# A change to a kernel

A Trainium2 kernel in raw Bass. Each change is traced through the code before it is run; then its result is given, and at the end why.

## The inputs

From the reference program:

~~~python
D_MODEL = 2048
BATCH = 1
SEQ = 256
DEPTH = 1
DEC_BATCH = 8
DEC_SEQ = 8
PAST_LEN = 256
PAGE_SIZE = 128
F32 = jnp.float32
N_META = 16
RMS_EPS = 1e-6
M_H = 4
M_DK = 128
M_DV = 256
M_CHUNK = 64
F_BIAS_INIT = 3.0
A_H = 8
A_DH = 128
IDX_H = 16
IDX_D = 64
TOPK_MAX = 256
Q_BLOCK = 128
REL_BUCKETS = 32
REL_MAX_DIST = 128
PEER_H = 8
PEER_DQ = 256
N_KEYS = 128
N_EXPERTS = N_KEYS * N_KEYS
PEER_TOPK = 16
PEER_BLOCK = 128
IN_SPLITS = (M_H * M_DK, M_H * M_DK, M_H * M_DV, M_H * M_DV, M_H, M_H,
             A_H * A_DH, A_H * A_DH, A_H * A_DH, IDX_H * IDX_D, IDX_D, IDX_H)
P_IN = sum(IN_SPLITS)
MIX = M_H * M_DV + A_H * A_DH
kernel_name = 'mlstm_dsa_peer_hybrid_step'
_drawn_inputs = setup_inputs
def setup_inputs(seed: int = 0) -> dict:
    key = jax.random.key(seed)
    ks = jax.random.split(key, 24)
    n_pages = PAST_LEN // PAGE_SIZE
    n_used = DEC_BATCH * n_pages
    n_pool = n_used + max(1, n_used // 4)
    def nrm(k, shape, s):
        return jax.random.normal(k, shape, F32) * s
    page_table = jax.random.permutation(ks[8], n_pool)[:n_used].reshape(DEC_BATCH, n_pages).astype(jnp.int32)
    return {
        'x_prompt': nrm(ks[0], (BATCH, SEQ, D_MODEL), 1.0),
        'x_sample': nrm(ks[1], (DEC_BATCH, DEC_SEQ, D_MODEL), 1.0),
        'cache_k': nrm(ks[2], (DEPTH, n_pool, PAGE_SIZE, A_H, A_DH), 1.0),
        'cache_v': nrm(ks[3], (DEPTH, n_pool, PAGE_SIZE, A_H, A_DH), 1.0),
        'cache_kidx': nrm(ks[4], (DEPTH, n_pool, PAGE_SIZE, IDX_D), 1.0),
        'state_C': nrm(ks[5], (DEPTH, DEC_BATCH, M_H, M_DK, M_DV), 0.1),
        'state_n': nrm(ks[6], (DEPTH, DEC_BATCH, M_H, M_DK), 0.1),
        'state_m': nrm(ks[7], (DEPTH, DEC_BATCH, M_H), 1.0),
        'page_table': page_table,
        'meta_tokens': nrm(ks[9], (N_META, D_MODEL), 1.0),
        'rel_bias': nrm(ks[10], (REL_BUCKETS, A_H), 0.5),
        'final_norm_g': 1.0 + nrm(ks[11], (D_MODEL,), 0.02),
        'norm1_g': 1.0 + nrm(ks[12], (DEPTH, D_MODEL), 0.02),
        'w_in': nrm(ks[13], (DEPTH, D_MODEL, P_IN), D_MODEL ** -0.5),
        'b_i': nrm(ks[14], (DEPTH, M_H), 0.1),
        'b_f': F_BIAS_INIT + nrm(ks[15], (DEPTH, M_H), 0.1),
        'mh_norm_g': 1.0 + nrm(ks[16], (DEPTH, M_H * M_DV), 0.02),
        'w_out': nrm(ks[17], (DEPTH, MIX, D_MODEL), MIX ** -0.5),
        'norm2_g': 1.0 + nrm(ks[18], (DEPTH, D_MODEL), 0.02),
        'peer_wq': nrm(ks[19], (DEPTH, D_MODEL, PEER_H * PEER_DQ), D_MODEL ** -0.5),
        'peer_k1': nrm(ks[20], (DEPTH, PEER_H, N_KEYS, PEER_DQ // 2), (PEER_DQ // 2) ** -0.5),
        'peer_k2': nrm(ks[21], (DEPTH, PEER_H, N_KEYS, PEER_DQ // 2), (PEER_DQ // 2) ** -0.5),
        'peer_u': nrm(ks[22], (DEPTH, N_EXPERTS, D_MODEL), D_MODEL ** -0.5),
        'peer_v': nrm(ks[23], (DEPTH, N_EXPERTS, D_MODEL), PEER_H ** -0.5),
    }
def setup_inputs(seed=0):
    import zlib
    import numpy as np
    out = dict(_drawn_inputs(seed))
    spreads = {}
    factors = {'final_norm_g': 8.423, 'b_f': 8.0, 'mh_norm_g': 3.107, 'norm2_g': 3.274}
    for name, (base, spread) in spreads.items():
        noise = np.random.default_rng([zlib.crc32(name.encode()), seed]).standard_normal(out[name].shape)
        drawn = base * np.exp(spread * noise) if base else spread * noise
        out[name] = __import__('jax').numpy.asarray(drawn.astype(out[name].dtype))
    for name, factor in factors.items():
        out[name] = (out[name] * factor).astype(out[name].dtype)
    return out
~~~

## The kernel

This version passes the check below. Parts that the changes do not touch are left out, as marked.

~~~python
from contextlib import ExitStack
import numpy as np
import concourse.bass as bass
from concourse import mybir
ALU = mybir.AluOpType
ACT = mybir.ActivationFunctionType
F32 = mybir.dt.float32
I32 = mybir.dt.int32
U32 = mybir.dt.uint32
FR = mybir.dt.float32r
AX_X = mybir.AxisListType.X
P = 128
D = 2048
KC = D // P
META, SEQ, SB, ST = 16, 256, 8, 8
TP = META + SEQ
TS = SB * ST
T = TP + TS
N = SEQ + TS
MH, DK, DV = 4, 128, 256
AH, DH = 8, 128
IH, ID = 16, 64
TOPK_P = 64
PAST, PAGE = 256, 128
TOPK_S = (PAST + ST) // 4
KS = PAST + ST
QW = AH * ST // 2
QG = AH // 2 * (QW + ST)
NK = 128
PH, PK = 8, 16
BUCKETS = 32
EPS = 1e-6
NEG = -1.0e30
GONE = -3.0e38
C_MQ, C_MK, C_MV, C_MO = 0, 512, 1024, 2048
C_IG, C_FG = 3072, 3076
C_AQ, C_AK, C_AV, C_IQ, C_IK, C_IW = 3080, 4104, 5128, 6152, 7176, 7240
J_MQ, J_MK, J_MV, J_MO, J_AQ, J_AK, J_AV, J_IQ = 0, 4, 8, 16, 24, 32, 40, 48
NJ = 56
TILES = NJ + 2
SLOTS = [*range(J_IQ, J_IQ + 8)]
# ... lines 42 to 44 left out
HEAD_FIRST = 18
IX_FIRST = 34
NO_META = {*range(J_MQ, J_MQ + 4), *range(J_MO, J_MO + 8), *range(J_AQ, J_AQ + 8), *range(J_IQ, J_IQ + 8)}
NAT = [(0, 128), (128, 128), (256, 16), (TP, TS)]
XTILES = [(0, 128), (128, 128), (256, 80)]
NTILES = [(0, 128), (128, 128), (256, 64)]
BTW = 400
RW = 528
NG, ND, NW, NF, NH = 4, 4, 6, 6, 4
NQ = 3
HELD = (KC - 2, KC - 1)
RING = KC - len(HELD)
SEEN = (META + P, TP)
SINCE = (0, 112, 240)
SCORE_AT = (0, 256, 400, 416)
SAMPLE_ORDER = (0, 4, 1, 5, 2, 6, 3, 7)
SAMPLE_BANK = {0: 0, 1: 0, 4: 1, 5: 1, 2: 2, 3: 2, 6: 3, 7: 3}
HD = 1024
HSTEPS = 6
POINTS_B = 2 * KC + 3 + 4 + 2 * KC + 1 + 8
LD = 256
SMALL_LOADS = 11
SM_W = (128, 80)
SM = 208
def bucket_of(rel):
    rel = np.maximum(rel, 0)
    half = BUCKETS // 2
    nf = np.maximum(rel, 1).astype(np.float32)
    scale = np.float32(np.log(128 / half))
    large = half + (np.log(nf / np.float32(half)).astype(np.float32) / scale * np.float32(BUCKETS - half)).astype(np.int32)
    return np.where(rel < half, rel, np.minimum(large, BUCKETS - 1))
def constants():
# ... lines 77 to 80 left out
    out["iota"] = np.tile(np.arange(P), (P, 1))
# ... lines 82 to 92 left out
    out["same_t"] = (p % ST)[:, None] == np.tile(np.arange(ST), SB)[None]
# ... lines 94 to 99 left out
    at, packed, col = {}, [], 0
    for name, a in out.items():
        at[name] = (col, a.shape)
# ... lines 103 to 105 left out
def plan_jobs():
# ... lines 107 to 117 left out
    jobs = [("natki",)]
    jobs += [("nat", i, q) for i in range(4) for q in range(2, 6)]
    jobs += [("bs",)]
    jobs += [("nout",)]
# ... lines 122 to 151 left out
def build(nc, a, o, consts, const_at):
    JOB, HOME, TURN = plan_jobs()
    ctx = ExitStack()
    base = 16512
    def at(name, offset, shape, dt=F32):
        return nc.alloc_sbuf_tensor_at(name, shape, dt, offset=base + offset, align_bytes=4)
    def sem(name):
        return ctx.enter_context(nc.semaphore(name))
    UV_DR = a["peer_uv"]
    ROUNDS = [PH * PK, PH * PK, PH * PK // 2]
    FIRST = [0, PH * PK, 2 * PH * PK]
    TOTAL = sum(ROUNDS)
    COLS = [P, P, TS]
    def tile_of(r):
        t = 0 if r < FIRST[1] else 1 if r < FIRST[2] else 2
        return t, r - FIRST[t]
    APART = tuple(range(3, PH * PK - 4, 4))
    def sums_by(r):
        return r + 1 - sum(1 for n in APART if n <= r)
    def row_used(eng, r):
        if r in APART:
            eng.wait_ge(S["apart_done"], APART.index(r) + 1)
        else:
            eng.wait_ge(S["acc_done"], sums_by(r))
    def rounds_by(point):
        return min(point, POINTS_B) * 3 // 2 + max(0, point - POINTS_B)
    def full_read(eng, n):
        part, k = n // KC, n % KC
        if k == KC - 1:
            take(eng, (("wo", "wq")[part], 0, 3))
        else:
            eng.wait_ge(S["wk_used"], (KC - 1) * part + k + 1)
    def raw_row(n):
        return held[HELD.index(n)] if n in HELD else wf[n % NF]
    def ring_row(part, f, k):
        return RING * f + k if part == 2 else 2 * RING + KC * f + k
    def tail_sync(sp, out):
        def full_rows(w, part, rows_=range(KC)):
            for k in rows_:
                n = KC * part + k
                if n >= NF:
                    full_read(sp, n - NF)
                sp.dma_start(raw_row(n)[:], w[P * k:P * k + P, :]).then_inc(wf_in[n % NF], 16)
# ... lines 195 to 209 left out
        def broadcast(dst, src, done):
            sp.dma_start(dst[:], bass.AP(tensor=src.tensor, offset=src.offset, ap=[[0, P], [1, D]])).then_inc(S[done], 16)
# ... lines 212 to 265 left out
        def sample_turn():
            b = open_bank(("sT2",))
            evacuated(pe, ("sO",))
            for c in range(AH // 2):
                mm = flip(b[:, c * P:(c + 1) * P], outS[:, c * DH:(c + 1) * DH], P)
            close(mm)
        def query(t, q, what):
            b = open_bank((what, t, q))
            evacuated(pe, (("wq" if what == "qt" else "qt"), t, q))
            for n in range(4):
                part = slice((4 * q + n) * P, (4 * q + n + 1) * P)
                if what == "qt":
                    mm = flip(b[:, n * P:(n + 1) * P], qqn[t][:, part], P)
                else:
                    mm = pe.matmul(b[:, n * P:(n + 1) * P], x2T[t][:, 4 * q + n, :], kT12[:, 4 * q + n, :], start=True, stop=True)
            close(mm)
        def first_query(k):
            if k == KC - 4:
                query(0, 0, "qt")
            elif k == KC - 3:
                pe.wait_ge(S["keys_in"], 16)
                query(0, 0, "pS")
            elif k == KC - 2:
                query(0, 1, "qt")
# ... lines 290 to 295 left out
                def cell(k, d):
                    n = KC * part + k
                    pe.wait_ge(S["wk_lo"], n + 1)
                    cols = slice(512 * d, 512 * d + 512)
                    pe.matmul(outs[d][:], lh[:, k, :], wfh[n % NH][:, cols], start=(k == 0), stop=False)
                    pe.matmul(outs[d][:], ll[:, k, :], wfh[n % NH][:, cols], start=False, stop=False)
                    mm = pe.matmul(outs[d][:], lh[:, k, :], wfl[n % NF][:, cols], start=False, stop=(k == KC - 1))
                    if k == KC - 1:
                        close(mm)
                    elif d == 3:
                        mm.then_inc(S["wk_used"], 1)
# ... lines 307 to 375 left out
        def beside():
            point[0] += 1
            while done[0] < rounds_by(point[0]) - 1:
                add_rows(done[0])
                done[0] += 1
# ... lines 381 to 384 left out
    def weight_high(act, n):
        act.wait_ge(wf_in[n % NF], 16 * (n // NF + 1))
        if n >= NH:
            full_read(act, n - NH)
        nc.scalar.copy(wfh[n % NH][:], raw_row(n)[:]).then_inc(S["wk_hi"], 1)
    def weight_low(dve, n):
        dve.wait_ge(S["wk_hi"], n + 1)
        nc.vector.tensor_tensor(wfl[n % NF][:], raw_row(n)[:], wfh[n % NH][:].bitcast(F32), ALU.subtract).then_inc(S["wk_lo"], 1)
    def tail_scalar(act, link):
        def exp_gate(t, h):
            act.wait_ge(S["best_done"], PH * t + h + 1)
            nc.scalar.activation(gate[t][:, h, :], gate[t][:, h, :], ACT.Exp, accum_out=gsum[t][:, h:h + 1]).then_inc(S["gate_exp"], 1)
        def row_squares(t):
            w = COLS[t]
            row_used(act, FIRST[t] + ROUNDS[t] - 1)
            for d in range(4):
                ins = nc.scalar.activation(h1[t][0:w, 512 * d:512 * d + 512], accs[t][d][0:w, :], ACT.Square, accum_out=ssq[0:w, d:d + 1])
            ins.then_inc(S["sums_sq"], 1)
        def row_root(t):
            w = COLS[t]
            act.wait_ge(S["sums_ms"], t + 1)
            nc.scalar.activation(ssq[0:w, 0:1], ssq[0:w, 0:1], ACT.Sqrt).then_inc(S["sums_rms"], 1)
# ... lines 407 to 429 left out
        def evacuate(key, dst):
            b = take(act, key)
            give(nc.scalar.copy(dst, b[:] if len(dst.shape) == 2 else b[:].rearrange("p (n w) -> p n w", n=4)), key)
        def project(g, beside):
            tiles = ((0,), (1, 2))[g]
            def squares_of(t, d):
                evacuated(act, ("wo", t, d))
                part = slice(512 * d, 512 * d + 512)
                return nc.scalar.activation(x2n[t][:, part], h1[t][:, part], ACT.Square, accum_out=nst[t][:, d:d + 1])
# ... lines 439 to 465 left out
            for t in tiles:
                for q in range(4):
                    if g:
                        evacuate(("xt", t, q), x2T[t][:, 4 * q:4 * q + 4, :])
                    else:
                        b = take(act, ("xt", 0, q))
                        nc.scalar.copy(lh[:, 4 * q:4 * q + 4, :], b[:].rearrange("p (n w) -> p n w", n=4)).then_inc(S["lhs_hi"], 1)
                    if q % 2:
                        beside()
# ... lines 475 to 505 left out
        def beside():
            point[0] += 1
            while done[0] < min(rounds_by(point[0]), TOTAL):
                one_gelu(done[0])
                done[0] += 1
            if point[0] in gate_at:
                exp_gate(*gate_at[point[0]])
# ... lines 513 to 517 left out
        row_root(2)
    def tail_pool(pool):
        take(pool, ("wq", 0, 3))
        for t in range(3):
            if t == 2:
                pool.wait_ge(S["c_rows"], 1)
            ids = expert2 if t == 2 else expert[t]
            for j in range(ROUNDS[t]):
                r = FIRST[t] + j
                if t < 2 and j % PK == 0:
                    pool.wait_ge(S["e_done"], PH * t + j // PK + 1)
                if r >= NG:
                    row_used(pool, r - NG)
                nc.gpsimd.indirect_dma_start(out=rows_in[r % NG][:], out_offset=None, in_=UV_DR,
                                             in_offset=bass.IndirectOffsetOnAxis(ap=ids[:, j:j + 1], axis=0)).then_inc(row_in[r % NG], 16)
# ... lines 533 to 535 left out
        def top_pair(tops, places, src):
            link(nc.vector.max(tops[:, 0:8], src))
            link(nc.vector.max_index(places[:, 0:8], tops[:, 0:8], src))
        def next_pair(tops, places, src):
            link(nc.vector.match_replace(src, tops[:, 0:8], src, GONE))
            link(nc.vector.max(tops[:, 8:16], src))
            link(nc.vector.max_index(places[:, 8:16], tops[:, 8:16], src))
        def key_of(n):
            link(nc.vector.tensor_tensor(equal[:], rows3(placef[:, n, :]), cols3(iota[:, 0:PK]), ALU.is_equal))
            link(nc.vector.tensor_tensor(equal[:], equal[:], cols3(bestf[:, n, :]), ALU.mult))
            link(nc.vector.tensor_reduce(slot[:, n, :], equal[:], AX_X, ALU.add))
# ... lines 547 to 570 left out
        def halves():
            dve.wait_ge(S["e_done"], PH * 3)
            dve.wait_ge(S["gate_done"], PH * 3)
            flat = gate[2][:].rearrange("p h k -> p (h k)")
            for n in range(2):
                half = slice(TS * n, TS * n + TS)
                link(nc.vector.tensor_copy(gate2[half, :], flat[half, half]))
                ins = nc.vector.tensor_copy(expert2[half, :], expert[2][half, half])
            ins.then_inc(S["c_rows"], 1)
        def row_mean(t):
            w = COLS[t]
            dve.wait_ge(S["sums_sq"], t + 1)
            link(nc.vector.tensor_reduce(yst[0:w, 0:1], ssq[0:w, 0:4], AX_X, ALU.add))
            nc.vector.tensor_scalar(ssq[0:w, 0:1], yst[0:w, 0:1], 1.0 / D, EPS, ALU.mult, ALU.add).then_inc(S["sums_ms"], 1)
        def row_out(t):
            w = COLS[t]
            dve.wait_ge(S["sums_rms"], t + 1)
            link(nc.vector.reciprocal(yst[0:w, 1:2], ssq[0:w, 0:1]))
            dve.wait_ge(S["gf_in"], 16)
            for d in range(4):
                part = slice(512 * d, 512 * d + 512)
                ins = nc.vector.scalar_tensor_tensor(h1[t][0:w, part], accs[t][d][0:w, :], yst[0:w, 1:2], gf[0:w, part], ALU.mult, ALU.mult)
                if t == 2 or d == 3:
                    ins.then_inc(S["y_done"], 1)
        def one_dot(r):
            t, j = tile_of(r)
            dve.wait_ge(row_in[r % NG], 16 * (r // NG + 1))
            u = rows_in[r % NG][:, 0:D]
            nc.vector.tensor_tensor_reduce(u, u, x2n[t][:], 1.0, 0.0, ALU.mult, ALU.add, dots[t % 2][:, j:j + 1]).then_inc(S["dot_done"], 1)
        def apart(r):
            n = APART.index(r)
            dve.wait_ge(S["weight_done"], r + 1)
            if n:
                dve.wait_ge(S["apart_done"], n)
            nc.vector.scalar_tensor_tensor(h1[0][:], rows_in[r % NG][:, D:2 * D], dots[0][:, r:r + 1], h1[0][:], ALU.mult, ALU.add).then_inc(S["apart_done"], 1)
        def row_work(r):
            t, j = tile_of(r)
            if t and j == 1:
                row_mean(t - 1)
            if t and j == 2:
                row_out(t - 1)
        def project(g, beside):
            tiles = ((0,), (1, 2))[g]
            def add_input(t, d):
                part = slice(512 * d, 512 * d + 512)
                b = take(dve, ("wo", t, d))
                give(nc.vector.tensor_tensor(h1[t][:, part], h1[t][:, part], b[:], ALU.add), ("wo", t, d))
# ... lines 618 to 662 left out
        def samples_twice():
            evacuated(dve, ("sT2",))
            link(nc.vector.tensor_tensor(ident2[:], ident[:, 0:TS], ident[:, TS:P], ALU.add))
            for n in range(2):
                ins = nc.vector.tensor_copy(mix2[:, :, TS * n:TS * n + TS], mixC[:])
            ins.then_inc(S["mix_dup"], 1)
# ... lines 669 to 701 left out
    with ctx:
# ... lines 703 to 708 left out
        PR = 29696
        CH = T * 4
        projT = at("projT", PR, [P, NJ, T])
        xnat = at("xnat", PR, [P, 3, D])
        WR = PR + NJ * CH
        wring = [at(f"wring{s}", WR + s * 16384, [P, KC, LD]) for s in range(2)]
        mixA, mixB = [at(f"mix{n}", WR + 33024 + 8192 * n, [P, KC, P]) for n in range(2)]
        mixC = at("mixC", WR + 33024 + 16384, [P, KC, TS])
        mix = (mixA, mixB, mixC)
        NR = WR + 33024 + KC * CH
# ... lines 719 to 722 left out
        xnh = at("xnh", NR + 512, [P, KC, T], FR)
        xnl = at("xnl", WR + 33024, [P, KC, T], FR)
        wh = [at(f"wh{s}", NR + 22016 + 8192 * s, [P, KC, P], FR) for s in range(2)]
        wl = [at(f"wl{s}", WR + s * 16384, [P, KC, LD], FR) for s in range(2)]
        CS = NR + 41024
        c1 = at("c1", CS, [P, const_at["bucket_hot"][0] - NC0])
        def const(name):
            c, shape = const_at[name]
            return c1[0:shape[0], c - NC0:c - NC0 + shape[1]]
# ... lines 732 to 738 left out
        LATE = PR + 42112
# ... lines 740 to 749 left out
        ccol = at("ccol", cc, [P, 4, MH])
        ecol = at("ecol", cc + 64, [P, 3, MH])
        keep = [at(f"keep{i}", 1792 + 1088 * i, [P, TP]) for i in range(2)]
        wcol = at("wcol", 3968, [P, 2, IH])
        top8 = at("top8", 4096, [P, 8])
        n0 = at("n0", cc + 240, [P, SB, MH])
        abc = at("abc", cc + 368, [P, SB])
        hst = at("hst", cc + 432, [P, 12])
        dlast = at("dlast", cc + 480, [P, 3])
        st = at("st", WR + 31632, [P, 8])
        bi = at("bi", small, [MH, 1])
        bf = at("bf", small + 4, [MH, 1])
        m0 = at("m0", small + 8, [MH, SB])
        pages = at("pages", small + 40, [1, SB * 2], I32)
        nrow = at("nrow", small + 104, [SB * MH, P])
        relb = at("relb", small + 616, [BUCKETS, AH])
        npr = at("npr", small + 648, [P, MH])
        nsa = at("nsa", small + 664, [P, SB * MH])
        nout = at("nout", WR + 33024 + 20480, [SB * MH, P])
        HQ = PR + J_AQ * CH
        gated = at("gated", HQ, [P, 3, SEQ])
        mv_nat = at("mv_nat", HQ + 3072, [P, 4, DV + 1])
        kw = at("kw", HQ + 7200, [P, 3, DK])
        mk_nat = at("mk_nat", HQ + 8736, [TS, DK])
        decayS = at("decayS", HQ + 9248, [TS, TS])
        gatedS = at("gatedS", HQ + 9504, [TS, TS])
        HK = PR + J_AK * CH
        C0 = at("C0", HK, [P, SB, DV + 1])
        cout = at("cout", HK + 8224, [P, DV])
        kwz = at("kwz", HK + 9248, [TS, SB, DK])
        qz = at("qz", HK + 13344, [P, SB, TS // 2 + ST])
        hnorm = [at(f"hnorm{s}", HK + 14624 + 1024 * s, [P, DV]) for s in range(2)]
        hnormS = at("hnormS", HK + 16672, [TS, DV])
        AV = PR + J_AV * CH
        relu = [at(f"relu{s}", AV + 6400 + s * 1088, [P, TP]) for s in range(3)]
        TS0 = NR + 32832
        natk = [at(f"natk{s}", WR + 16896 + s * 2048, [P, 512]) for s in range(2)]
        nki = at("nki", WR + 20992, [P, 4, ID])
        bt = at("bt", 8192, [P, AH, BTW])
        logit = [at(f"logit{s}", PR + 1088 * s, [P, TP]) for s in range(3)]
        probT = [at(f"probT{s}", PR + 3264 + s * 1536, [P, 3, P]) for s in range(2)]
        SI = PR + 16384
        iqz = at("iqz", WR + 24640, [P, SB, P])
        kiT = at("kiT", SI + 4096, [P, SB, KS])
        reluS = at("reluS", WR, [P, SB, KS])
        wz = at("wz", TS0, [P, SB * (TS + ST)])
        kT = [at(f"kT{s}", o_, [P, AH, KS]) for s, o_ in enumerate((NR, 113408))]
        pz = at("pz", 92672, [P, 2, AH, 2 * TS - ST])
        vpage = [at(f"vpage{s}", o_, [P, 2, AH * DH]) for s, o_ in enumerate((PR, PR + 8192, SI))]
        pzn = at("pzn", NR + 38400, [TS, AH, TS])
        newS = at("newS", NR + 40448, [AH * ST, TS])
        same8 = at("same8", NR + 40704, [TS, SB])
        qpad = at("qpad", 100352, [P, NQ, 2 * QG])
        scoreS = at("scoreS", 134752, [TS, KS])
        keepS = at("keepS", TS0 + 4352, [TS, KS])
        biasS = at("biasS", 133696, [AH * ST, KS])
        top8S = at("top8S", TS0 + 5408, [TS, 8])
        logitS = [at(f"logitS{s}", AV + 2304 + s * 1056, [AH * ST, KS]) for s in range(2)]
        stS = at("stS", AV + 4416, [AH * ST, 4])
        outS = at("outS", 8192, [P, AH * DH // 2])
        h1 = [at(f"h1_{n}", 8192 + 8192 * n, [P, D]) for n in range(3)]
        rows_in = [at(f"rows_in{n}", 32768 + 16384 * n, [P, 2 * D]) for n in range(NG)]
        diag = [at(f"diag{n}", 98304 + 512 * n, [P, P]) for n in range(ND)]
        wk = [at(f"wk{n}", 100352 + 4096 * n, [P, HD]) for n in range(NW)]
        full_at = [100352 + 8192 * n for n in range(3)] + [62464 + 8192 * n for n in range(3)]
        wf = [at(f"wf{n}", o_, [P, D]) for n, o_ in enumerate(full_at)]
        wfl = [at(f"wfl{n}", o_, [P, D], FR) for n, o_ in enumerate(full_at)]
        wfh = [at(f"wfh{n}", o_, [P, D], FR) for n, o_ in enumerate((46080, 54272, 29696, 37888))]
        held = [at(f"held{n}", o_, [P, D]) for n, o_ in enumerate((WR + 33024, 162560))]
        lh = at("lh", 16640, [P, KC, P], FR)
        ll = at("ll", 176384, [P, KC, P], FR)
        TK = 124928
        sums = at("sums", TK, [P, PK])
# ... lines 823 to 835 left out
        ident2 = at("ident2", TK + 3168, [P, TS])
        gf = at("gf", WR + 33024, [P, D])
        mix2 = at("mix2", 128512, [P, KC, P])
        x2n = [at(f"x2n{n}", 154368 + 8192 * n, [P, D]) for n in range(3)]
        x2T = [at(f"x2T{n}", o_, [P, KC, P]) for n, o_ in enumerate((178944, WR + 33024 + 8192, 128512))]
        qqn = [at(f"qqn{n}", o_, [P, D]) for n, o_ in enumerate((187136, 178944, 187136))]
        sc = [at(f"sc{n}", o_, [P, 2 * PH, NK]) for n, o_ in enumerate((187136, 178944, 187136))]
# ... lines 843 to 849 left out
        bank = [ctx.enter_context(nc.psum_tensor(f"bank{i}", [P, 512], F32)) for i in range(8)]
        accs = [bank[4:8], bank[0:4], bank[4:8]]
        rb_dram = nc.dram_tensor("rb_dram", (AH, RW), F32).ap()
        bank_free = [sem(f"bank_free{i}") for i in range(8)]
        mm_ready = sem("mm_ready")
        S = {n: sem(n) for n in (
# ... lines 856 to 870 left out
        def take(eng, key):
            eng.wait_ge(mm_ready, JOB[key] + 1)
            return bank[HOME[key]]
        def give(ins, key):
            return ins.then_inc(bank_free[HOME[key]], 1)
        def evacuated(eng, key):
            eng.wait_ge(bank_free[HOME[key]], TURN[key] + 1)
        def banks_idle(eng, key, which=range(8)):
            for b in which:
                n = sum(1 for k in JOB if HOME[k] == b and JOB[k] <= JOB[key])
                if n > 0:
                    eng.wait_ge(bank_free[b], n)
        def tile_width(n):
            return SM_W[n] if n < 2 else P
        def tile_tokens(n):
            return META if n >= 2 and SLOTS[n - 2] in NO_META else 0
        def evacuated_by(n):
            return ("proj_lo", 2 * (n // 4) + n % 4 + 1) if n % 4 < 2 else ("proj_hi", 2 * (n // 4) + n % 4 - 1)
# ... lines 889 to 894 left out
        def _(sp):
            def out(dst, src):
                outs_sent[0] += 1
                sp.dma_start(dst, src).then_inc(S["out_sent"], 16)
            def load_block(b):
                if b >= 2:
                    sp.wait_ge(S["proj_mm"], 2 * (b - 1))
                if b == 0:
                    dst, src = wring[0][:, :, 0:SM], a["w_small"].rearrange("(k p) n -> p k n", p=P)
                else:
                    j = SLOTS[2 * (b - 1)]
                    col = C_MQ + P * j if j < J_AQ else C_AQ + P * (j - J_AQ)
                    dst, src = wring[b % 2][:], a["w_in"][0].rearrange("(k p) n -> p k n", p=P)[:, :, col:col + LD]
                sp.dma_start(dst, src).then_inc(S[f"w_in{b % 2}"], 16)
# ... lines 909 to 943 left out
            def load_C(h):
                sp.dma_start(C0[:, :, 0:DV], a["state_C"][0][:, h].rearrange("b k v -> k b v")).then_inc(S["c_in"], 16)
            for b in range(5, TILES // 2):
                load_block(b)
                if b == HEAD_FIRST // 2:
                    evacuated(sp, ("bt", AH - 1))
                    load_C(0)
                h, part = divmod(b - HEAD_FIRST // 2 - 2, 2)
                if part == 0 and 0 <= h < MH:
                    for g in range(4):
                        evacuated(sp, ("sC", h, g))
                    sp.dma_start(o["C_sample"][0][:, h].rearrange("b k v -> k b v"), C0[:, :, 0:DV]).then_inc(S["c_sent"], 16)
                    sp.wait_ge(S["c_sent"], 16 * (h + 1))
                    if h + 1 < MH:
                        load_C(h + 1)
                elif part == 1 and 0 <= h < MH:
                    evacuated(sp, ("mC", h))
                    sp.dma_start(o["C_prompt"][0, 0, h], cout[:]).then_inc(S["cout_sent"], 16)
            def rows_out(name, i, c=None):
                c0_, w_ = NAT[i]
                if i < 3:
                    dst = o[f"{name}_prompt"][0, 0]
                    dst = dst.rearrange("t h d -> t (h d)") if name != "kidx" else dst
                    dst = dst[c0_:c0_ + w_]
                else:
                    dst = o[f"{name}_sample"][0].rearrange("b t h d -> (b t) (h d)") if name != "kidx" \
                        else o[f"{name}_sample"][0].rearrange("b t d -> (b t) d")
                if c is not None:
                    dst = dst[:, c:c + 512]
                return dst
            evacuated(sp, ("natki",))
            for i, (_, w_) in enumerate(NAT):
                sp.dma_start(rows_out("kidx", i), nki[0:w_, i, :]).then_inc(S["ki_sent"], 16)
            for i, (_, w_) in enumerate(NAT):
                evacuated(sp, ("nat", i, 3))
                evacuated(sp, ("nat", i, 2))
                sp.dma_start(rows_out("v", i), av_nat[0:w_, i, :]).then_inc(S["v_sent"], 16)
                for q in (4, 5):
                    evacuated(sp, ("nat", i, q))
                    sp.dma_start(rows_out("k", i, 512 * (q - 4)), natk[q % 2][0:w_, :])\
                        .then_inc(S[f"natk_sent{q % 2}"], 16)
            sp.dma_start(o["m_prompt"][0].rearrange("a h -> h a"), mrow[:, TP - 1:TP], allow_slow_non_contiguous=True).then_inc(S["m_sent"], 16)
            sp.dma_start(o["m_sample"][0].rearrange("b h -> h b"),
                         mrow[:, TP:T].rearrange("h (b t) -> h b t", t=ST)[:, :, ST - 1], allow_slow_non_contiguous=True).then_inc(S["m_sent"], 16)
            evacuated(sp, ("nout",))
            out(o["n_prompt"][0, 0], nrow[0:MH, :])
            out(o["n_sample"][0].rearrange("b h d -> (b h) d"), nout[:])
            for s in range(2):
                sp.wait_ge(S[f"natk_sent{s}"], 64)
            sp.wait_ge(S["ki_sent"], 64)
            sp.wait_ge(S["mix_done"], 3)
            sp.wait_ge(S["cout_sent"], 64)
            sp.wait_ge(S["v_sent"], 64)
            page = [sp.value_load(pages[0:1, n:n + 1], min_val=0, max_val=a["cache_v"].shape[1] - 1) for n in range(2 * SB)]
            def load_keys(b):
                for g in range(2):
                    sp.dma_start(kT[b % 2][:, :, P * g:P * g + P], a["keys_t"][page[2 * b + g]]).then_inc(S[f"k_in{b % 2}"], 16)
            def load_values(b):
                for g in range(2):
                    sp.dma_start(vpage[b % 3][:, g, :], a["cache_v"][0, page[2 * b + g]].rearrange("t h d -> t (h d)")).then_inc(S[f"v_in{b % 3}"], 16)
            for b in range(SB):
                for g in range(2):
                    sp.dma_start(kiT[:, b, P * g:P * g + P], a["kidx_t"][page[2 * b + g]]).then_inc(S["ki_in"], 16)
            sp.wait_ge(S["m_sent"], 32)
            evacuated(sp, ("bs",))
            load_keys(0)
            load_keys(1)
            evacuated(sp, ("aO", 1, AH - 1))
            for b in range(3):
                load_values(b)
            take(sp, ("sL", 0))
            load_keys(2)
            for b in range(2, SB):
                if b + 1 < SB:
                    take(sp, ("sL", b - 1))
                    load_keys(b + 1)
# ... lines 1020 to 1026 left out
        def _(pe):
            def open_bank(key):
                if TURN[key]:
                    pe.wait_ge(bank_free[HOME[key]], TURN[key])
                return bank[HOME[key]]
            def close(mm):
                mm.then_inc(mm_ready, 1)
            def flip(out_, in_, rows):
                return pe.transpose(out_, in_, ident[0:rows, 0:rows])
            def index_step(i, h):
                e = ID * (h % 2)
                t0 = META + P * i
                b = open_bank(("ix", i, h))
                close(pe.matmul(b[:, 0:SEEN[i]], projT[e:e + ID, J_IQ + h // 2, t0:t0 + P], ikT[e:e + ID, 0:SEEN[i]], start=True, stop=True))
# ... lines 1041 to 1100 left out
            def head_states(h):
                pe.wait_ge(S["kwz_done"], h + 1)
                for n, q in enumerate(SAMPLE_ORDER):
                    g = SAMPLE_BANK[q]
                    rows_ = slice(TS // 2 * (q // 4), TS // 2 * (q // 4) + TS // 2)
                    b = open_bank(("sC", h, g)) if q % 2 == 0 else bank[HOME["sC", h, g]]
                    mm = pe.matmul(b[:, DV * (q % 2):DV * (q % 2) + DV], kwz[rows_, q, :], mv_nat[rows_, 3, 0:DV], start=True, stop=True)
                    if q % 2:
                        close(mm)
# ... lines 1110 to 1181 left out
            for i, (c, w) in enumerate(NAT):
                for q, j in ((2, J_AV), (3, J_AV + 4), (4, J_AK), (5, J_AK + 4)):
                    b = open_bank(("nat", i, q))
                    for n in range(4):
                        mm = flip(b[0:w, n * P:(n + 1) * P], projT[:, j + n, c:c + w], P)
# ... lines 1187 to 1232 left out
            def head_tokens(h):
                return heads_out[TS * (h % 2):TS * (h % 2) + TS, DH * (h // 2):DH * (h // 2) + DH]
# ... lines 1235 to 1276 left out
        def _(act):
            steps = [0]
            def link(ins):
                steps[0] += 1
                ins.then_inc(S["act_step"], 1)
                act.wait_ge(S["act_step"], steps[0])
            def row_square(i):
                w = XTILES[i][1]
                act.wait_ge(S[f"x_in{i}"], (32, 16, 32)[i])
                nc.scalar.activation(squares[0:w, :], xnat[0:w, i, :], ACT.Square, accum_out=rms1[0:w, i:i + 1]).then_inc(S["square"], 1)
                act.wait_ge(S["mean_done"], i + 1)
                nc.scalar.activation(rms1[0:w, i:i + 1], rms1[0:w, i:i + 1], ACT.Sqrt).then_inc(S["rms_done"], 1)
            def token_high(i):
                c, w = XTILES[i]
                for q in range(4):
                    b = take(act, ("x", i, q))
                    nc.scalar.copy(xnh[:, 4 * q:4 * q + 4, c:c + w], b[:, 0:4 * w].rearrange("p (n w) -> p n w", n=4)).then_inc(S["xnh_done"], 1)
            def high(n):
                b, w = n // 2, tile_width(n)
                if n % 2 == 0:
                    act.wait_ge(S[f"w_in{b % 2}"], 16 * (b // 2 + 1))
                if n >= 2:
                    act.wait_ge(S["proj_mm"], n - 1)
                nc.scalar.copy(wh[n % 2][:, :, 0:w], wring[b % 2][:, :, P * (n % 2):P * (n % 2) + w]).then_inc(S["w_hi"], 1)
            def tile_out(n):
                act.wait_ge(S["proj_mm"], n + 1)
                t0 = tile_tokens(n)
                if n == 0:
                    ins = nc.scalar.copy(ikT[:], bank[0][:, 0:T])
                elif n == 1:
                    ins = nc.scalar.mul(iwT[:], bank[1][64:64 + IH, 0:T], scale_i)
                else:
                    ins = nc.scalar.copy(projT[:, SLOTS[n - 2], t0:T], bank[n % 4][:, t0:T])
                ins.then_inc(S["proj_lo"], 1)
            def index_relu(i, h):
                k = i * IH + h
                if k >= 3:
                    act.wait_ge(S["relu_used"], k - 2)
                b = take(act, ("ix", i, h))
                give(nc.scalar.activation(relu[k % 3][:, 0:SEEN[i]], b[:, 0:SEEN[i]], ACT.Relu), ("ix", i, h))
            def head_decay(h):
                for f in range(2):
                    b = take(act, ("nV", h, f))
                    nc.scalar.copy(mv_nat[:, 0:2, P * f:P * f + P], b[:, 0:2 * P].rearrange("p (j e) -> p j e", j=2))
                    nc.scalar.copy(mv_nat[0:META, 2, P * f:P * f + P], b[0:META, 2 * P:3 * P])
                    give(nc.scalar.copy(mv_nat[0:TS, 3, P * f:P * f + P], b[0:TS, 3 * P:4 * P]), ("nV", h, f))
                act.wait_ge(S["decay_raw"], 2 * h + 1)
                for j in range(3):
# ... lines 1325 to 1353 left out
            token_high(0)
            row_square(2)
            token_high(1)
            token_high(2)
            for n in range(TILES + 2):
                if n < TILES:
                    high(n)
                if n >= 2 and (n - 2) % 4 < 2:
                    tile_out(n - 2)
                if IX_FIRST < n <= IX_FIRST + IH:
                    for k in (2 * (n - 1 - IX_FIRST), 2 * (n - 1 - IX_FIRST) + 1):
                        index_relu(*divmod(k, IH))
                if n == 4:
                    act.wait_ge(S["gates"], 1)
                    link(nc.scalar.activation(tmp[:], tmp[:], ACT.Exp, scale=-1.0))
                    nc.scalar.activation(tmp[:], tmp[:], ACT.Ln, bias=1.0).then_inc(S["gates_ln"], 1)
                elif n == 9:
                    act.wait_ge(S["rows_done"], 1)
                    nc.scalar.activation(erow[:], mrow[:], ACT.Exp, scale=-1.0)
                    nc.scalar.activation(wrow[:, TP:T], wrow[:, TP:T], ACT.Exp).then_inc(S["rows_exp"], 1)
                elif HEAD_FIRST < n <= HEAD_FIRST + 4 * MH and (n - HEAD_FIRST) % 4 == 1:
                    if n == HEAD_FIRST + 1:
                        act.wait_ge(S["head_zero"], 1)
                    head_decay((n - HEAD_FIRST - 1) // 4)
                elif HEAD_FIRST < n <= HEAD_FIRST + 4 * MH and (n - HEAD_FIRST) % 4 == 2:
                    head_squares((n - HEAD_FIRST - 2) // 4)
                elif n == 38:
                    name, count = evacuated_by(2 + SLOTS.index(J_MO + 7))
                    act.wait_ge(S[name], count)
                    link(nc.scalar.activation(projT[:, J_MO:J_MO + 8, META:T], projT[:, J_MO:J_MO + 8, META:T], ACT.Sigmoid))
            b = take(act, ("natki",))
            for i, (_, w) in enumerate(NAT):
                ins = nc.scalar.copy(nki[0:w, i, :], b[0:w, ID * i:ID * i + ID])
            give(ins, ("natki",))
            for i, (_, w) in enumerate(NAT):
                for q in (4, 5):
                    if i:
                        act.wait_ge(S[f"natk_sent{q % 2}"], 16 * i)
                    b = take(act, ("nat", i, q))
                    give(nc.scalar.copy(natk[q % 2][0:w, :], b[0:w, :]), ("nat", i, q))
            for i in range(2):
                for h in range(AH + 3):
                    if h < AH:
                        k = i * AH + h
                        act.wait_ge(S["logit_done"], k + 1)
                        nc.scalar.activation(logit[k % 3][:, 0:SEEN[i]], logit[k % 3][:, 0:SEEN[i]], ACT.Exp, bias=st[:, k % 2:k % 2 + 1], scale=-1.0,
                                             accum_out=st[:, 2 + k % 2:3 + k % 2]).then_inc(S["exp_done"], 1)
                    if h < SB and i:
                        b = take(act, ("sI", h))
                        give(nc.scalar.activation(reluS[:, h, :], b[:, 0:KS], ACT.Relu), ("sI", h))
                    if 2 <= h < AH + 2:
                        k = i * AH + h - 2
                        b = take(act, ("aP", i, h - 2))
                        nc.scalar.copy(probT[k % 2][:, 0:1 + i, :], b[:, 0:(1 + i) * P].rearrange("p (n w) -> p n w", n=1 + i))
                        give(nc.scalar.copy(probT[k % 2][0:META, 1 + i, :], b[0:META, (1 + i) * P:(2 + i) * P]), ("aP", i, h - 2))
                    if h >= 3:
                        b = take(act, ("aO", i, h - 3))
                        give(nc.scalar.copy(mix[i][:, AH + h - 3, :], b[:, 0:P]), ("aO", i, h - 3))
            act.wait_ge(S["pz_zero"], 1)
            act.wait_ge(S["m_sent"], 32)
            act.wait_ge(S["mix_done"], 3)
            nc.scalar.copy(lh[:], mixA[:]).then_inc(S["lhs_hi"], 1)
            for q in range(SB + 1):
                if q < SB:
                    act.wait_ge(S["logitS_done"], q + 1)
                    nc.scalar.activation(logitS[q % 2][:], logitS[q % 2][:], ACT.Exp, bias=stS[:, q % 2:q % 2 + 1],
                                         accum_out=stS[:, 2 + q % 2:3 + q % 2]).then_inc(S["expS_done"], 1)
                if q:
                    n = q - 1
                    b = take(act, ("sP", n))
                    if n:
                        act.wait_ge(S["sO_done"], n)
                    give(nc.scalar.copy(pz[:, 0:2, :, TS - ST:TS], b[:, 0:2 * AH * ST].rearrange("p (n h t) -> p n h t", n=2, h=AH)), ("sP", n))
            for n in range(2):
                weight_high(act, n)
            b = take(act, ("sO",))
            give(nc.scalar.copy(outS[:], b[:]), ("sO",))
            weight_high(act, 2)
            b = take(act, ("sT2",))
            give(nc.scalar.copy(mixC[:, AH:2 * AH, :], b[:].rearrange("p (h t) -> p h t", h=AH)), ("sT2",))
            tail_scalar(act, link)
        @block.gpsimd
        def _(pool):
            def fill_queries(q):
                cells_ = qpad[:, q % NQ, :].rearrange("p (h x) -> p h x", x=QW + ST)[:, :, 0:ST]
                nc.gpsimd.tensor_copy(cells_, projT[:, J_AQ:J_AQ + AH, TP + ST * q:TP + ST * q + ST]).then_inc(S["qpad_done"], 1)
            evacuated(pool, ("gcols",))
            for h in range(AH):
                evacuated(pool, ("bt", h))
            nc.gpsimd.memset(mv_nat[:, :, DV:DV + 1], 1.0)
            nc.gpsimd.memset(gated[:], 0.0)
            nc.gpsimd.memset(qz[:], 0.0).then_inc(S["head_zero"], 1)
            for h in range(MH):
                pool.wait_ge(S["decay_done"], 2 * h + 2)
                pool.wait_ge(S["mk_copied"], h + 1)
                keys_ = mk_nat[:].rearrange("p (a k) -> p a k", a=1).to_broadcast([TS, SB, DK])
                ends = decayS[:].rearrange("p (b t) -> p b t", t=ST)[:, :, ST - 1:ST].to_broadcast([TS, SB, DK])
                nc.gpsimd.tensor_tensor(kwz[:], keys_, ends, ALU.mult).then_inc(S["kwz_done"], 1)
            pool.wait_ge(S["proj_mm"], TILES)
            nc.gpsimd.memset(wz[:], 0.0)
            nc.gpsimd.memset(iqz[:], 0.0).then_inc(S["iqz_zero"], 1)
            pool.wait_ge(S["iqz_zero"], 1)
            for n in range(2):
                rows_ = slice(ID * n, ID * n + ID)
                for c in range(IH // 2):
                    ins = nc.gpsimd.tensor_copy(iqz[rows_, :, (2 * c + n) * ST:(2 * c + n + 1) * ST],
                                                projT[rows_, J_IQ + c, TP:T].rearrange("p (b t) -> p b t", t=ST))
                ins.then_inc(S["iqz_half"], 1)
                pool.wait_ge(S["iqz_half"], n + 1)
            evacuated(pool, ("nat", 3, 3))
            nc.gpsimd.memset(qpad[:], 0.0).then_inc(S["qpad_zero"], 1)
            nc.gpsimd.memset(pz[:], 0.0).then_inc(S["pz_zero"], 1)
            pool.wait_ge(S["qpad_zero"], 1)
            for q in range(NQ):
                fill_queries(q)
            evacuated(pool, ("nout",))
            nc.gpsimd.tensor_copy(kiT[:, :, PAST:KS], ikT[:, TP:T].rearrange("p (b t) -> p b t", t=ST)).then_inc(S["iqz_done"], 1)
            for q in range(SB):
                if q >= 2:
                    take(pool, ("sL", q - 2))
                nc.gpsimd.tensor_copy(kT[q % 2][:, :, PAST:KS], projT[:, J_AK:J_AK + AH, TP + ST * q:TP + ST * q + ST]).then_inc(S["knew_done"], 1)
                if NQ <= q + 1 < SB:
                    fill_queries(q + 1)
            tail_pool(pool)
        @block.vector
        def _(dve):
            steps = [0]
            def link(ins):
                steps[0] += 1
                ins.then_inc(S["vec_step"], 1)
                dve.wait_ge(S["vec_step"], steps[0])
            def row_scale(i):
                w = XTILES[i][1]
                r, s = rms1[0:w, i:i + 1], rms1[0:w, 3 + i:4 + i]
                dve.wait_ge(S["square"], i + 1)
                nc.vector.tensor_scalar(r, r, 1.0 / D, EPS, ALU.mult, ALU.add).then_inc(S["mean_done"], 1)
                dve.wait_ge(S["rms_done"], i + 1)
                link(nc.vector.reciprocal(s, r))
                dve.wait_ge(S["g1_in"], 16)
                nc.vector.scalar_tensor_tensor(xnat[0:w, i, :], xnat[0:w, i, :], s, g1[0:w, :], ALU.mult, ALU.mult).then_inc(S["xn_done"], 1)
            def token_low(i):
                c, w = XTILES[i]
                for q in range(4):
                    b = take(dve, ("x", i, q))
                    dve.wait_ge(S["xnh_done"], 4 * i + q + 1)
                    give(nc.vector.tensor_tensor(xnl[:, 4 * q:4 * q + 4, c:c + w], b[:, 0:4 * w].rearrange("p (n w) -> p n w", n=4),
                                                 xnh[:, 4 * q:4 * q + 4, c:c + w].bitcast(F32), ALU.subtract), ("x", i, q))
            def low(n):
                w = tile_width(n)
                dve.wait_ge(S["w_hi"], n + 1)
                part = slice(P * (n % 2), P * (n % 2) + w)
                ring = n // 2 % 2
                nc.vector.tensor_tensor(wl[ring][:, :, part], wring[ring][:, :, part], wh[n % 2][:, :, 0:w].bitcast(F32), ALU.subtract).then_inc(S["w_lo"], 1)
            def tile_out(n):
                dve.wait_ge(S["proj_mm"], n + 1)
                t0 = tile_tokens(n)
                nc.vector.tensor_copy(projT[:, SLOTS[n - 2], t0:T], bank[n % 4][:, t0:T]).then_inc(S["proj_hi"], 1)
            def gate_inputs():
                b = bank[1]
                dve.wait_ge(S["proj_mm"], 2)
                nc.vector.tensor_scalar(li[:], b[0:MH, 0:T], bi[:, 0:1], None, ALU.add)
                nc.vector.tensor_scalar(mrow[:], b[32:32 + MH, 0:T], bf[:, 0:1], None, ALU.add).then_inc(S["gate_rows"], 1)
                dve.wait_ge(S["gate_rows"], 1)
                link(nc.vector.tensor_scalar(tmp[:], mrow[:], -1.0, None, ALU.mult))
                nc.vector.tensor_tensor(tmp[:], tmp[:], mrow[:], ALU.max).then_inc(S["gates"], 1)
            def scans(spans):
                for c, w, start in spans:
                    nc.vector.tensor_tensor_scan(bcum[:, c:c + w], lf[:, c:c + w], tmp[:, c:c + w], 0.0, ALU.add, ALU.add)
                    ins = nc.vector.tensor_tensor_scan(mrow[:, c:c + w], lf[:, c:c + w], li[:, c:c + w], start, ALU.add, ALU.max)
                link(ins)
            def gate_rows():
                link(nc.vector.tensor_tensor(rrow[:], bcum[:], mrow[:], ALU.subtract))
                nc.vector.tensor_tensor(crow[:], li[:], bcum[:], ALU.subtract)
                nc.vector.tensor_tensor(wrow[:, TP:T].rearrange("h (b t) -> h b t", t=ST), rrow[:, TP:T].rearrange("h (b t) -> h b t", t=ST),
                                        m0[:].rearrange("h (b a) -> h b a", a=1).to_broadcast([MH, SB, ST]), ALU.add).then_inc(S["rows_done"], 1)
            def index_sum(i, h):
                evacuated(dve, ("ix", i, h))
                k = i * IH + h
                w = SEEN[i]
                if h == 0:
                    ins = nc.vector.tensor_scalar(keep[i][:, 0:w], relu[k % 3][:, 0:w], wcol[:, i, 0:1], None, ALU.mult)
                else:
                    ins = nc.vector.scalar_tensor_tensor(keep[i][:, 0:w], relu[k % 3][:, 0:w], wcol[:, i, h:h + 1], keep[i][:, 0:w], ALU.mult, ALU.add)
                ins.then_inc(S["relu_used"], 1)
                dve.wait_ge(S["relu_used"], k + 1)
            def best_eight(i, n):
                causal = const("causal_p")[:, i * TP:i * TP + SEEN[i]]
                scores = keep[i][:, 0:SEEN[i]]
                if n == 0:
                    link(nc.vector.tensor_tensor(scores, scores, causal, ALU.add))
                link(nc.vector.max(top8[:], scores))
                link(nc.vector.match_replace(scores, top8[:], scores, GONE))
                if n == TOPK_P // 8 - 1:
                    link(nc.vector.tensor_scalar(scores, scores, -2.0e38, NEG, ALU.is_gt, ALU.mult))
                    link(nc.vector.tensor_tensor(scores, scores, causal, ALU.add))
# ... lines 1549 to 1570 left out
            def head_norm(h):
                b = [take(dve, key) for key in (("mN", h, 0), ("mN", h, 1), ("sN", h))]
                dve.wait_ge(S["den"], 3 * (h + 1))
                link(nc.vector.tensor_tensor(hst[:, 0:3], hst[:, 0:3], ecol[:, :, h], ALU.max))
                link(nc.vector.scalar_tensor_tensor(hst[:, 6:9], hst[:, 0:3], EPS, hst[:, 0:3], ALU.mult, ALU.mult))
                dve.wait_ge(S["ssq"], 3 * (h + 1))
                nc.vector.scalar_tensor_tensor(hst[:, 3:6], hst[:, 3:6], 1.0 / DV, hst[:, 6:9], ALU.mult, ALU.add).then_inc(S["var"], 1)
                dve.wait_ge(S["rms"], h + 1)
                link(nc.vector.reciprocal(hst[:, 9:12], hst[:, 3:6]))
                for i in range(2):
                    give(nc.vector.tensor_scalar(hnorm[i][:], b[i][:, 0:DV], hst[:, 9 + i:10 + i], None, ALU.mult), ("mN", h, i))
                give(nc.vector.tensor_scalar(hnormS[:], b[2][0:TS, 0:DV], hst[0:TS, 11:12], None, ALU.mult), ("sN", h))
            def head_states(h):
                for g, pair in enumerate(((0, 1), (4, 5), (2, 3), (6, 7))):
                    b = take(dve, ("sC", h, g))
                    for q in pair:
                        ins = nc.vector.scalar_tensor_tensor(C0[:, q, 0:DV], C0[:, q, 0:DV], abc[:, q:q + 1], b[:, DV * (q % 2):DV * (q % 2) + DV], ALU.mult, ALU.add)
                    give(ins, ("sC", h, g))
# ... lines 1589 to 1668 left out
            for i, (_, w) in enumerate(NAT):
                for q in (2, 3):
                    b = take(dve, ("nat", i, q))
                    give(nc.vector.tensor_copy(av_nat[0:w, i, (q - 2) * 512:(q - 1) * 512], b[0:w, :]), ("nat", i, q))
            b = take(dve, ("bs",))
            give(nc.vector.tensor_copy(biasS[:], b[0:AH * ST, 0:KS]), ("bs",))
# ... lines 1675 to 1744 left out
INS = ["x_prompt", "x_sample", "cache_k", "cache_v", "cache_kidx", "state_C", "state_n", "state_m", "page_table",
       "meta_tokens", "rel_bias", "final_norm_g", "norm1_g", "w_in", "b_i", "b_f", "mh_norm_g", "w_out", "norm2_g",
       "peer_wq", "peer_k1", "peer_k2", "peer_u", "peer_v"]
OUTS = [("y_prompt", (1, SEQ, D)), ("y_sample", (SB, ST, D)),
# ... lines 1749 to 1752 left out
def kernel(**inputs):
# ... lines 1754 to 1757 left out
    for name in INS:
# ... lines 1759 to 1762 left out
        a[name] = nc.dram_tensor(f"in_{name}", arrays[f"in_{name}"].shape, dt, kind="ExternalInput").ap()
    for name, shape in OUTS:
        o[name] = nc.dram_tensor(f"out_{name}", shape, F32, kind="ExternalOutput").ap()
# ... lines 1766 to 1772 left out
    a["w_small"] = nc.dram_tensor("in_w_small", small.shape, F32, kind="ExternalInput").ap()
    arrays["in_peer_uv"] = np.concatenate([arrays.pop("in_peer_u")[0], arrays.pop("in_peer_v")[0]], 1)
    a["peer_uv"] = nc.dram_tensor("in_peer_uv", arrays["in_peer_uv"].shape, F32, kind="ExternalInput").ap()
# ... lines 1776 to 1778 left out
    for name in ("keys_t", "kidx_t"):
        a[name] = nc.dram_tensor(f"in_{name}", arrays[f"in_{name}"].shape, F32, kind="ExternalInput").ap()
    keys = np.stack([arrays.pop("in_peer_k1")[0], arrays.pop("in_peer_k2")[0]], 1)
    arrays["in_keys"] = np.ascontiguousarray(keys.transpose(3, 0, 1, 2).reshape(P, 2 * PH * NK))
    a["keys"] = nc.dram_tensor("in_keys", arrays["in_keys"].shape, F32, kind="ExternalInput").ap()
    const_at, packed = constants()
    arrays["in_constants"] = packed
    consts = nc.dram_tensor("in_constants", packed.shape, F32, kind="ExternalInput").ap()
# ... lines 1787 to 1790 left out
~~~

## The check

Each version is built for the chip and then run in the instruction-level simulator with its race detector on. The run must end, and the outputs must be finite and agree with the reference within bounds. A version can fail by a data race, a semaphore race, a deadlock, NaN or inf, wrong values, a read of memory that it has not written, or a refusal by the build. The simulator fills memory that was never written with NaN and refuses most reads of bytes that still belong to an earlier tile.

## Change 1, to the kernel above

~~~diff
--- before.py
+++ after.py
@@ -783,7 +783,7 @@
         AV = PR + J_AV * CH
         relu = [at(f"relu{s}", AV + 6400 + s * 1088, [P, TP]) for s in range(3)]
         TS0 = NR + 32832
-        natk = [at(f"natk{s}", WR + 16896 + s * 2048, [P, 512]) for s in range(2)]
+        natk = [at(f"natk{s}", WR + s * 2048, [P, 512]) for s in range(8)]
         nki = at("nki", WR + 20992, [P, 4, ID])
         bt = at("bt", 8192, [P, AH, BTW])
         logit = [at(f"logit{s}", PR + 1088 * s, [P, TP]) for s in range(3)]
@@ -980,7 +980,7 @@
                 sp.dma_start(rows_out("v", i), av_nat[0:w_, i, :]).then_inc(S["v_sent"], 16)
                 for q in (4, 5):
                     evacuated(sp, ("nat", i, q))
-                    sp.dma_start(rows_out("k", i, 512 * (q - 4)), natk[q % 2][0:w_, :])\
+                    sp.dma_start(rows_out("k", i, 512 * (q - 4)), natk[2 * i + q % 2][0:w_, :])\
                         .then_inc(S[f"natk_sent{q % 2}"], 16)
             sp.dma_start(o["m_prompt"][0].rearrange("a h -> h a"), mrow[:, TP - 1:TP], allow_slow_non_contiguous=True).then_inc(S["m_sent"], 16)
             sp.dma_start(o["m_sample"][0].rearrange("b h -> h b"),
@@ -1387,10 +1387,8 @@
             give(ins, ("natki",))
             for i, (_, w) in enumerate(NAT):
                 for q in (4, 5):
-                    if i:
-                        act.wait_ge(S[f"natk_sent{q % 2}"], 16 * i)
                     b = take(act, ("nat", i, q))
-                    give(nc.scalar.copy(natk[q % 2][0:w, :], b[0:w, :]), ("nat", i, q))
+                    give(nc.scalar.copy(natk[2 * i + q % 2][0:w, :], b[0:w, :]), ("nat", i, q))
             for i in range(2):
                 for h in range(AH + 3):
                     if h < AH:
@@ -1400,6 +1398,9 @@
                                              accum_out=st[:, 2 + k % 2:3 + k % 2]).then_inc(S["exp_done"], 1)
                     if h < SB and i:
                         b = take(act, ("sI", h))
+                        if h == 0:
+                            for n in range(2):
+                                act.wait_ge(S[f"natk_sent{n}"], 64)
                         give(nc.scalar.activation(reluS[:, h, :], b[:, 0:KS], ACT.Relu), ("sI", h))
                     if 2 <= h < AH + 2:
                         k = i * AH + h - 2
~~~

### Trace

1. The diff, hunk by hunk.
 - Allocation: `natk` grows from two tiles at `WR + 16896 + s * 2048` to eight at `WR + s * 2048`. Each is [128, 512] F32, 2048 bytes a partition.
 - SP: the K-row store reads `natk[2 * i + q % 2]`. `natk_sent0` and `natk_sent1` keep their increments of 16.
 - ScalarE, nat loop: the wait on `natk_sent` for `16 * i` goes, and the copy writes `natk[2 * i + q % 2]`.
 - ScalarE, attention loop: at i = 1, h = 0, two waits for 64 precede the first write to `reluS`.

2. Indices and addresses. q = 4 gives 2i and q = 5 gives 2i + 1. So i = 0 uses slots 0 and 1, i = 2 uses 4 and 5, and i = 3 uses 6 and 7; all eight exist and each is written once. T = 336, CH = 1344, and WR = 29696 + 56 * 1344 = 104960. The new tiles therefore cover 104960 to 121344, and the old ones covered 121856 to 125952.

3. Do the earlier owners still use the range? It is exactly `wring[0]` and `wl[0]`. TILES is 58, so the last block is 28, which is even and sits in ring 0 with tiles 56 and 57. ScalarE runs `tile_out(57)` at n = 59, because 57 % 4 = 1, and that does `act.wait_ge(S["proj_mm"], n + 1)`, a wait for 58. The matmuls of tile 57 consume `wl[0]`, whose VectorE subtraction in turn reads `wring[0]`; printed code shows `low` raising `w_lo`, while the PE wait for it is in a left-out part. On the printed order, ScalarE writes `natk[0]` only after that count.

4. Does dropping the ScalarE wait overwrite a tile still being sent? Slots never repeat: i = 0, q = 4 writes slot 0; i = 1 writes slot 2; i = 3, q = 5 writes slot 7. SP issues each store after `evacuated(sp, ("nat", i, q))`, which the copy's `give` raises on completion. This reuse no longer exists, so the removed wait is not needed for it.

5. Are the new waits sound? Each of the two semaphores receives four increments of 16, from i = 0 to 3, so 64 is the full total. Up to four DMAs share a semaphore, but only the final total is awaited. The Trainium skill warns that, with DMAs in flight together on one semaphore, an intermediate count does not show which has landed; the full total does mean all have landed. SP issues these stores before anything that needs `sI`, so no cycle appears in the printed lines.

6. `reluS` is at WR, 8 * 264 * 4 = 8448 bytes, 104960 to 113408, over slots 0 to 3 and the start of slot 4. ScalarE waits for 64 on both semaphores before h = 0, and the later h follow on the same engine. Closed by `act.wait_ge(S[f"natk_sent{n}"], 64)`.

7. Who else writes the upper half? `kT[1]` is at 113408, [128, 8, 264], 8448 bytes, ending at 121856. That was exactly where the old `natk[0]` began. It now overlaps slots 4 to 7 (113152 to 121344). There are two writers. SP's `load_keys(1)` comes after `sp.wait_ge(S[f"natk_sent{s}"], 64)` for both, so that writer is ordered.

8. The second writer is GpSimd: `nc.gpsimd.tensor_copy(kT[q % 2][:, :, PAST:KS], ...)`. For q = 0 it writes `kT[0]`, at NR. For q = 1 it writes columns 256 to 263 of each head in `kT[1]`; `if q >= 2: take(...)` skips the wait. Head 0 is bytes 114432 to 114464, inside slot 4; head 3 is 117600 to 117632, inside slot 6 (117248 to 119296). All 128 partitions are written, including the 16 rows of i = 2 and the 64 rows of i = 3 that SP sends.

9. Does anything order that copy after SP's stores? GpSimd's waits before it are `evacuated(pool, ("nat", 3, 3))`, `qpad_zero`, and `evacuated(pool, ("nout",))`. The first and last count bank evacuations, not DMA completion. The `nout` evacuation is in left-out lines, but ScalarE's printed lines give no `nout`, and the printed waits on `natk_sent` are only SP's and ScalarE's at `sI`. GpSimd waits on neither. By the Trainium skill, only the completion semaphore shows that a DMA is done. The DMA read of slots 4 to 7 and this write are unordered.

10. Neighbours: `nki` at WR + 20992, `iqz` at WR + 24640 and `qpad` (100352 to 104192) stay clear. `pz` ends at 100352.

11. Forecast: slot reuse, counts and `reluS` close. The remaining fault is the GpSimd write of new keys into `kT[1]` against the K-row stores from `natk[4]` to `natk[7]`, with no wait between. The detector should report a data race, ahead of any wrong K rows.

Verdict before the run: it fails with a data race (chance of passing: 6 in 100).

### Result

The version failed with a data race.

~~~text
RaceCondition: Single-core race (core 0)
WRITE(kT1_141) without proper synchronization with prior op READ(natk4_125) that updates natk_sent0 to 48, but this WRITE only waited on natk_sent0 >= 0. The prior op is SDMA packets on HWDGE queue of SP (qSPDynamicHW) engines 0,1,2,3,4,5,6,7,8,9,10,11,12,13,14,15 (#81 on engine 0).
Prior Instruction I-391 :  SP DMACopy wait:S[bank_free3]>=4 out=[dt.float32@out_k_prompt_set+262144:[[1024, 16], [1, 512]]] in=[dt.float32@natk4_125_set:[[512, 16], [1, 512]]] queue=qSPDynamicHW mode=Copy oob_is_err=True cce_op=AluOpType.bypass single_packet=False ant_dge_precooked=True  update:S[natk_sent0]+=16
Current Instruction I-11289 :  PL TensorCopy out=[dt.float32@kT1_141_set+256:[[2112, 128], [264, 8], [1, 8]]] in=[dt.float32@projT_52_set+11032:[[18816, 128], [336, 8], [1, 8]]]  update:S[knew_done]++1
~~~

## Trying a fix

Steps 8 and 9 found it: `natk4_125` is the 16-row store of i = 2, q = 4, third on `natk_sent0`, hence 48; I-11289 is q = 1's `kT1_141` copy. GpSimd must wait there for 64 on both semaphores, since slots 4 to 7 lie underneath.

~~~diff
--- before.py
+++ after.py
@@ -1473,4 +1473,7 @@
                 if q >= 2:
                     take(pool, ("sL", q - 2))
+                elif q == 1:
+                    for n in range(2):
+                        pool.wait_ge(S[f"natk_sent{n}"], 64)
                 nc.gpsimd.tensor_copy(kT[q % 2][:, :, PAST:KS], projT[:, J_AK:J_AK + AH, TP + ST * q:TP + ST * q + ST]).then_inc(S["knew_done"], 1)
                 if NQ <= q + 1 < SB:
~~~

Each semaphore receives four increments of 16, so 64 on both covers every K-row store before `kT[1]` is written. SP issues those stores after the nat evacuations, and no printed line makes them depend on q = 1, so no cycle appears. Later GpSimd copies follow the same waits, and `reluS` and `load_keys(1)` already have theirs. The remaining risk is an unprinted tile inside the eight new slots. Chance of passing: 88 in 100.

The patched version passed the check.

The run confirms that the wait at q = 1 closes the reported race and that no second fault shows in the simulator; the patched version was not run on a chip. It cures the fault. The change keeps its eight slots and its dropped ScalarE waits. What it gives up is overlap: the q = 1 copy into `kT[1]` now waits for all K-row stores, while the q = 0 copy does not.

## Why change 1 failed

The deciding rule, from the Trainium skill's DMA page, is that only the full completion count shows a DMA has finished; a PSUM evacuation does not. In the passing kernel the addresses protected the pair: the old `natk[0]` began at 121856, where `kT[1]` ends, so Pool needed no wait. A chip is exposed too: the copy could replace K rows still being sent. Not run.

The trace in hindsight. Steps 8 and 9 decided it, and the message bears them out. Step 9 lists only the last three of GpSimd's waits; the earlier printed ones, such as the one on `proj_mm`, are not on `natk_sent` either. Step 7 counts writers of `kT[1]`; `wk[3]` to `wk[5]`, `wf[1]` and `wf[2]`, and `wfl[1]` and `wfl[2]`, at 108544 to 124928, are later owners of the same bytes that it leaves out. Step 3 rested partly on left-out PE lines, and step 9 on the left-out evacuation of `nout`. The pass of the patched version settles, for the simulator, the `reluS` ordering of step 6, the dropped wait of step 4 and the absence of a cycle in step 5.

To carry over. When staging tiles that DMAs read are moved or multiplied, list every later writer of each byte range on every engine. Check that each such engine's waits show the DMA complete, most directly by its full completion count, waited for by the engine itself or through a later signal that depends on such a wait; a wait by the issuing queue does not by itself cover an engine that takes no such signal, and a wait for a PSUM evacuation that follows no wait showing the DMA complete says nothing of the DMA.
